# A change to a kernel

A Trainium2 kernel in raw Bass. Each change is traced through the code before it is run; then its result is given, and at the end why.

## The inputs

From the reference program:

~~~python
D_MODEL = 1024
BATCH = 1
SEQ = 256
DEPTH = 1
DEC_BATCH = 1
DEC_SEQ = 1024
PAST_LEN = 128
D_A = 1024
A_CHUNK = 128
A_GROUPS = 8
A_GROUP_DIM = D_A // A_GROUPS
D_B = 1024
B_HEAD_DIM = 128
B_HEADS = D_B // B_HEAD_DIM
B_CHUNK = 16
N_EXPERTS = 16
EXPERT_FF = 1024
CAPACITY_FACTOR = 2
EPS = 1e-6
SPLIT_SIZES = (D_A, D_A, D_B, D_B, D_B, D_B, D_B, D_MODEL, D_MODEL)
D_IN = 2 * D_A + 5 * D_B + 2 * D_MODEL
kernel_name = "hybrid_gmlp_hgrn2_ec_encoder"
_drawn_inputs = setup_inputs
def setup_inputs(seed: int = 0) -> dict:
    key = jax.random.key(seed)
    ks = jax.random.split(key, 20)
    f32 = jnp.float32
    def nrm(k, shape, scale):
        return jax.random.normal(k, shape, f32) * scale
    return {
        'x_prompt': nrm(ks[0], (BATCH, SEQ, D_MODEL), 1.0),
        'x_sample': nrm(ks[1], (DEC_BATCH, DEC_SEQ, D_MODEL), 1.0),
        'norm1_g': 1.0 + nrm(ks[2], (DEPTH, D_MODEL), 0.02),
        'w_in': nrm(ks[3], (DEPTH, D_MODEL, D_IN), D_MODEL ** -0.5),
        'a_vnorm_g': 1.0 + nrm(ks[4], (DEPTH, D_A), 0.02),
        'a_spatial_w': nrm(ks[5], (DEPTH, A_GROUPS, A_CHUNK, A_CHUNK), A_CHUNK ** -0.5),
        'a_spatial_b': 1.0 + nrm(ks[6], (DEPTH, A_GROUPS, A_CHUNK), 0.02),
        'b_lb_logits': 1.0 + nrm(ks[7], (2, DEPTH, D_B), 0.1),
        'b_onorm_g': 1.0 + nrm(ks[8], (DEPTH, B_HEAD_DIM), 0.02),
        'w_branch_a': nrm(ks[9], (DEPTH, D_A, D_MODEL), D_A ** -0.5),
        'w_branch_b': nrm(ks[10], (DEPTH, D_B, D_MODEL), D_B ** -0.5),
        'w_out': nrm(ks[11], (DEPTH, D_MODEL, D_MODEL), D_MODEL ** -0.5),
        'norm2_g': 1.0 + nrm(ks[12], (DEPTH, D_MODEL), 0.02),
        'w_router': nrm(ks[13], (DEPTH, D_MODEL, N_EXPERTS), D_MODEL ** -0.5),
        'w_exp_gate': nrm(ks[14], (DEPTH, N_EXPERTS, D_MODEL, EXPERT_FF), D_MODEL ** -0.5),
        'w_exp_up': nrm(ks[15], (DEPTH, N_EXPERTS, D_MODEL, EXPERT_FF), D_MODEL ** -0.5),
        'w_exp_down': nrm(ks[16], (DEPTH, N_EXPERTS, EXPERT_FF, D_MODEL), EXPERT_FF ** -0.5),
        'final_g': 1.0 + nrm(ks[17], (D_MODEL,), 0.02),
    }
def setup_inputs(seed=0):
    import zlib
    import numpy as np
    out = dict(_drawn_inputs(seed))
    spreads = {}
    factors = {'a_vnorm_g': 5.754,
     'a_spatial_b': 5.931,
     'b_onorm_g': 4.906,
     'norm2_g': 3.549,
     'final_g': 2.871}
    for name, (base, spread) in spreads.items():
        noise = np.random.default_rng([zlib.crc32(name.encode()), seed]).standard_normal(out[name].shape)
        drawn = base * np.exp(spread * noise) if base else spread * noise
        out[name] = __import__('jax').numpy.asarray(drawn.astype(out[name].dtype))
    for name, factor in factors.items():
        out[name] = (out[name] * factor).astype(out[name].dtype)
    return out
~~~

## The kernel

This version passes the check below. Parts that the changes do not touch are left out, as marked.

~~~python
import math
from contextlib import ExitStack, contextmanager
import concourse.bass as bass
from concourse import mybir
F32 = mybir.dt.float32
F32R = mybir.dt.float32r
U32 = mybir.dt.uint32
U8 = mybir.dt.uint8
ALU = mybir.AluOpType
ACT = mybir.ActivationFunctionType
AX = mybir.AxisListType
P = 128
D = 1024
KC = D // P
T_PROMPT = 256
T_SAMPLE = 1024
T = T_PROMPT + T_SAMPLE
NT = T // P
NT_PROMPT = T_PROMPT // P
GROUPS = D // P
HEADS = D // P
NE = 16
CAP_S = 2 * T_SAMPLE // NE
CAP_P = 2 * T_PROMPT // NE
SLOTS = CAP_S + CAP_P
# ... lines 26 to 32 left out
TILE = 32
INNER = 6
CREDIT = 8
HG_GATES = 4
COL_U, COL_V, COL_Q, COL_I, COL_ZF, COL_ZB, COL_GO, COL_GA, COL_GB = (j * D for j in range(9))
# ... lines 38 to 40 left out
class Stage:
# ... lines 42 to 57 left out
    def sb(self, name, shape, dt=F32):
        return self.ctx.enter_context(self.nc.sbuf_tensor(f"{self.name}_{name}", shape, dt))
    def next_address(self):
        return (self.nc.sbuf_base + 31) // 32 * 32
    def over(self, name, shape, at):
        return self.nc.alloc_sbuf_tensor_at(f"{self.name}_{name}", shape, F32, offset=at)
# ... lines 64 to 73 left out
        before, Stage.used = Stage.used, []
# ... lines 75 to 82 left out
def weight_buffers(st, i, with_raw=True):
    raw = st.sb(f"w_raw{i}", [P, KC, P]) if with_raw else None
    return raw, st.sb(f"w_hi{i}", [P, KC, P], F32R), st.sb(f"w_lo{i}", [P, KC, P], F32R)
class WeightStream:
    def __init__(self, st, per, first_tile=None, cuts=EVEN):
        self.st, self.per = st, per
# ... lines 89 to 97 left out
        self.raw, self.hi, self.lo = ([x] for x in first_tile)
        for i in range(1, ring):
            raw, hi, lo = weight_buffers(st, i, i < 2)
# ... lines 101 to 105 left out
        self.hi_ready = st.sem("w_hi_ready")
        self.lo_ready = st.sem("w_lo_ready")
# ... lines 108 to 121 left out
    def split_hi(self, nc, act, r, t):
        rs = self.raw_slot[t]
        s, back = self.place(r, t)
        n = self.per * r + t - back
        turn = self.raw_slot.count(rs) * r + self.raw_slot[:t + 1].count(rs)
        act.wait_ge(self.group_done, self.parts * (n + 1 + CREDIT))
        act.wait_ge(self.loaded[rs], 16 * turn)
        nc.scalar.activation(self.hi[s][:], self.raw[rs][:], ACT.Copy).then_inc(self.hi_ready, 1)
    def split_lo(self, nc, pool, r, t):
        rs, s = self.raw_slot[t], self.place(r, t)[0]
        pool.wait_ge(self.hi_ready, self.per * r + t + 1 + CREDIT)
        nc.gpsimd.tensor_tensor(self.lo[s][:], self.raw[rs][:], self.hi[s][:].bitcast(F32),
                                ALU.subtract).then_inc(self.lo_ready, 1)
    def multiply(self, nc, pe, r, t, part, x_hi, x_lo, rows=None):
# ... lines 136 to 167 left out
def norm_in(nc, C, x_prompt, x_sample, norm1_g, b_lb_logits, b_onorm_g, a_vnorm_g, h_hi, h_lo, next_tile):
    PAIRS = NT // 2
    with Stage(nc, "n1") as st:
# ... lines 171 to 178 left out
        w_loaded, w_hi_ready, w_lo_ready = (st.sem(n) for n in ("w_loaded", "w_hi_ready", "w_lo_ready"))
# ... lines 180 to 249 left out
    C.ident = st.sb("ident", [P, P])
    C.ones = st.sb("ones", [P, P])
    C.eps = st.sb("eps", [P, 1])
    C.mask = st.sb("mask", [P, INNER, TILE], U8)
    C.lb = st.sb("lb", [P, 2, HEADS])
    C.one_minus_lb = st.sb("one_minus_lb", [P, 2, HEADS])
    C.onorm = st.sb("onorm", [P, 1])
    C.vnorm = st.sb("vnorm", [P, GROUPS])
def constants(nc, C, b_lb_logits, b_onorm_g, a_vnorm_g, load_ahead):
    with Stage(nc, "const") as s:
        logits = s.sb("logits", [P, 2, HEADS])
        top, expo, prob = (s.sb(n, [P, 2, HEADS]) for n in ("top", "expo", "prob"))
# ... lines 262 to 322 left out
    return bass.AP(tensor=ap.tensor, offset=ap.offset + t0, ap=[list(ap.ap[0]), [2 * b, n // (2 * b)], [row + b, 2], [1, b]])
def over(ap, n):
    return ap.unsqueeze(2).broadcast_to([P, ap.shape[1], n])
def hgrn2(nc, C, w_in, h_hi, h_lo, yb_dram, sg_dram, next_tiles):
    order = (COL_Q, COL_ZF, COL_ZB, COL_I, COL_GO)
    TQ, TZF, TZB, TI, TGO = range(5)
    with Stage(nc, "hg") as st:
        W = WeightStream(st, len(order), C.first_tile)
        GATES = len(next_tiles) - 1
# ... lines 332 to 353 left out
        def partners(j, c, i):
# ... lines 355 to 357 left out
            first = i * TILE // b % 2 == 0
# ... lines 359 to 380 left out
        def sp_round(sp, r, done, first=False):
# ... lines 382 to 467 left out
        def pe_step(pe, g, j):
            if j == DIAG:
# ... lines 470 to 472 left out
                for c in range(NT):
                    for i in range(P // TILE):
                        own, dst = slice(c * P + i * TILE, c * P + (i + 1) * TILE), inner_out(j)[i * TILE:(i + 1) * TILE, c, :]
                        nc.tensor.matmul(dst, K_odd[:, own], q[:, own], start=True, stop=False)
                    for i in range(P // TILE):
                        own, dst = slice(c * P + i * TILE, c * P + (i + 1) * TILE), inner_out(j)[i * TILE:(i + 1) * TILE, c, :]
                        mm = nc.tensor.matmul(dst, K_rest[:, own], q[:, own], start=False, stop=True)
            elif j <= LEVELS:
# ... lines 481 to 487 left out
                for c in range(NT):
                    for i in range(P // TILE):
# ... lines 490 to 492 left out
                        dst = inner_out(j)[rows, c, :] if at is None else Gc[rows, c, at]
# ... lines 494 to 580 left out
        def k_level(eng, ops, g, j):
# ... lines 582 to 588 left out
            for i in range(n):
                F, tot = ((f_f, tot_f), (f_b, tot_b))[i % 2]
                total = total_of(F, tot, j - 1).rearrange("p (m n) -> p m n", n=n)[:, :, i ^ 1]
                dst = new if i in (0, 3) else rest
# ... lines 593 to 743 left out
def gmlp(nc, C, w_in, w_s, b_s, h_hi, h_lo, ya_dram, next_tile):
    PER, ROUNDS = 2, GROUPS // 2
    with Stage(nc, "gm") as st:
# ... lines 747 to 800 left out
        def pool_v_round(pool, r):
            for t in range(PER):
# ... lines 803 to 806 left out
                src = v[:, bass.ds(n, 1), :].rearrange("p a t -> p (a t)")
# ... lines 808 to 843 left out
        def act_u_round(act, i):
            for t in range(PER):
# ... lines 846 to 850 left out
                nc.scalar.activation(wsT[t][:], turned, ACT.Copy).then_inc(s["wsT_ready"], 1)
                act.wait_ge(s["ya_ready"], n - 1 + CREDIT)
                act_move(act, ROUNDS + i, t)
        def dve_u_round(dve, i):
            for t in range(PER):
# ... lines 856 to 859 left out
                nc.vector.tensor_tensor(chunks(vn[t][:]), vg, over(rstd[:], P), ALU.mult).then_inc(s["vn_ready"], 1)
# ... lines 861 to 869 left out
        with st.block() as block:
# ... lines 871 to 917 left out
            def _(dve):
# ... lines 919 to 923 left out
                nc.vector.tensor_reduce(var[:], ssq[:].rearrange("p g c -> p c g"), AX.X, ALU.add).then_inc(s["rstd_ready"], 1)
# ... lines 925 to 931 left out
class RowSplit:
    def __init__(self, st, src, ring, parts, hi, lo):
        self.src, self.ring, self.hi, self.lo = src, ring, hi, lo
# ... lines 935 to 938 left out
    def load(self, sp):
        for i, (k, c) in enumerate(self.pieces):
# ... lines 941 to 945 left out
            sp.dma_start(self.ring[b], self.src[k * P:(k + 1) * P, c]).then_inc(self.loaded[b], 16)
    def split_hi(self, nc, act, i):
        k, c = self.pieces[i]
        b = i % len(self.ring)
        act.wait_ge(self.loaded[b], 16 * (i // len(self.ring) + 1))
        nc.scalar.activation(self.hi[:, k, c], self.ring[b], ACT.Copy).then_inc(self.hi_ready, 1)
    def split_lo(self, eng, ops, parity, done, start=0, stop=None):
        for i, (k, c) in enumerate(self.pieces):
            if i % 2 == parity and start <= i < (stop or len(self.pieces)):
                eng.wait_ge(self.hi_ready, i + 1)
                ops.tensor_tensor(self.lo[:, k, c], self.ring[i % len(self.ring)], self.hi[:, k, c].bitcast(F32),
                                  ALU.subtract).then_inc(done, 1)
# ... lines 958 to 962 left out
def merge(nc, C, name, w_in, col_gate, w_branch, y_dram, m_in, m_out, h_hi, h_lo, next_tile):
    PER = 2
    GATE, BRANCH = 0, 1
    with Stage(nc, name) as st:
# ... lines 967 to 976 left out
        def sp_tail(sp, r):
# ... lines 978 to 981 left out
            sp.dma_start(m_out[bass.ds(r * P, P), :], m[:]).then_inc(s["m_stored"], 16)
        def sp_prev(sp, r):
            if adds:
                sp.wait_ge(s["added"], W.parts * (r + CREDIT))
                st.stand(sp)
                sp.dma_start(m_prev[:], m_in[bass.ds(r * P, P), :]).then_inc(s["m_prev_loaded"], 16)
# ... lines 988 to 1071 left out
def mix_route(nc, C, w_in, w_branch, w_out, y_dram, sg_dram, m_in, x_prompt, x_sample, norm2_g, w_router, x3, h2, w_first, h_hi, h_lo):
    ORDER = tuple(range(NT_PROMPT, NT)) + tuple(range(NT_PROMPT))
    NS = NT - NT_PROMPT
    HALF = D // 2
    WAVES_S, WAVES_P = CAP_S // 8, CAP_P // 8
    XR, HR = 4, 3
    GATES = KC - HG_GATES
# ... lines 1079 to 1081 left out
    with Stage(nc, "mx") as st:
# ... lines 1083 to 1123 left out
        ssq, var, std, rstd, top, total, inv = (piece(spare, 5 * P + i * NT, NT) for i in range(7))
# ... lines 1125 to 1131 left out
        first, second = small(2, NE), small(2, NE)
        flip = small(P)
        wins, best = (piece(own_m_prev, 2 * D + P + i * NE, NE) for i in range(2))
        assert at[0] <= 3 * D
# ... lines 1136 to 1143 left out
        s = {n: st.sem(n) for n in (
            "t_hi_ready", "t_lo_ready", "y_hi_ready", "y_lo_ready", "y_late_hi", "y_late_lo", "sg_loaded", "group_done", "gate_moved", "branch_moved", "added",
            "loaded", "w_hi_ready", "w_lo_ready", "m_hi_ready", "m_lo_ready", "wo_done", "x2_ready",
# ... lines 1147 to 1153 stand in the diff
        y_loaded = [st.sem(f"y_loaded{i}") for i in range(KEPT)]
        w_loaded = [st.sem(f"w_loaded{i}") for i in range(3)]
# ... lines 1156 to 1161 left out
        def sp_tile(sp, n):
# ... lines 1163 to 1165 left out
            src = cols(w_in, COL_GB + (HG_GATES + n) * P) if n < GATES else cols(w_branch, (n - GATES) * P)
            sp.dma_start(w_raw[n % 2][:], src).then_inc(t_loaded[n % 2], 16)
# ... lines 1168 to 1181 left out
        def sp_w(sp, k):
            if k >= 3:
                sp.wait_ge(s["w_lo_ready"], k - 2)
# ... lines 1185 to 1195 left out
        def sp_store(sp, i):
# ... lines 1197 to 1199 left out
            sp.dma_start(rows(h2, ORDER[i]), h[i % HR]).then_inc(h_stored[i % HR], 16)
        def act_tile(act, n):
# ... lines 1202 to 1206 left out
            nc.scalar.activation(w_hi[n % 2][:], w_raw[n % 2][:], ACT.Copy).then_inc(s["t_hi_ready"], 1)
# ... lines 1208 to 1210 left out
        def act_y(act, k):
            act.wait_ge(y_loaded[k], 16)
            nc.scalar.activation(y_hi(k), y_raw[k], ACT.Copy).then_inc(s["y_hi_ready"], 1)
# ... lines 1214 to 1216 left out
        def act_y_late(act, part, k):
# ... lines 1218 to 1221 left out
            nc.scalar.activation(y_hi(k)[:, c], y_raw[k % KEPT][:, c], ACT.Copy).then_inc(s["y_late_hi"], 1)
# ... lines 1223 to 1243 left out
        def act_w(act, k):
# ... lines 1245 to 1249 left out
            nc.scalar.activation(o_hi(k), o_raw[k % 3], ACT.Copy).then_inc(s["w_hi_ready"], 1)
        def dve_w(dve, k):
            dve.wait_ge(s["w_hi_ready"], k + 1)
            nc.vector.tensor_tensor(o_lo(k), o_raw[k % 3], o_hi(k).bitcast(F32), ALU.subtract).then_inc(s["w_lo_ready"], 1)
# ... lines 1254 to 1260 left out
        def act_m(act, i):
            if i >= NT:
                return
            if i >= 2:
                act.wait_ge(s["wo_done"], i - 1)
# ... lines 1266 to 1268 left out
            nc.scalar.activation(m_hi[i % 2][:], tokens(i), ACT.Copy).then_inc(s["m_hi_ready"], 1)
# ... lines 1270 to 1293 left out
        def pe_wo(pe, i, between):
# ... lines 1295 to 1298 left out
            for k in range(KC):
                if i == 0:
                    pe.wait_ge(s["w_lo_ready"], k + 1)
# ... lines 1302 to 1305 left out
                if k == KC - 1:
                    mm.then_inc(s["wo_done"], 1)
# ... lines 1308 to 1338 left out
        def pe_aff_p(pe):
            pe.wait_ge(s["prob_ready"], 2)
            pe.wait_ge(s["aff_ready"], 1)
            for t in range(NT_PROMPT):
                mm = nc.tensor.transpose(affT_p[:, t * P:(t + 1) * P], prob_p[:, t, :], C.ident[:])
            mm.then_inc(s["aff_turned"], 1)
        def act_norm(act, i):
            act.wait_ge(s["x2_ready"], i + 1)
            if i >= HR:
                act.wait_ge(h_stored[i % HR], 16 * (i // HR))
                act.wait_ge(s["h_turned"], i - HR + 1)
            nc.scalar.activation(h[i % HR], x[i % XR][:], ACT.Square, accum_out=ssq[:, i:i + 1]).then_inc(s["ssq_ready"], 1)
            act.wait_ge(s["var_ready"], i + 1)
            nc.scalar.activation(std[:, i:i + 1], var[:, i:i + 1], ACT.Sqrt).then_inc(s["std_ready"], 1)
        def act_turned(act, i):
# ... lines 1354 to 1356 left out
            nc.scalar.activation(hT[i % 2][:], turned[:], ACT.Copy).then_inc(s["hT_ready"], 1)
        def act_partial(act, i):
# ... lines 1359 to 1361 left out
            nc.scalar.activation(partial[:], quads, ACT.Copy).then_inc(s["partial_ready"], 1)
# ... lines 1363 to 1365 left out
        def dve_add(dve, i):
            dve.wait_ge(s["wo_done"], i + 1)
# ... lines 1368 to 1372 left out
        def dve_norm(dve, i):
# ... lines 1374 to 1380 left out
            if i >= HR:
                dve.wait_ge(h_stored[i % HR], 16 * (i // HR))
                dve.wait_ge(s["h_turned"], i - HR + 1)
# ... lines 1384 to 1386 left out
        def dve_softmax(dve, n, ts, last):
# ... lines 1388 to 1391 left out
            nc.vector.tensor_reduce(top[:, ts], logits[:, ts, :], AX.X, ALU.max).then_inc(s["top_ready"], 1)
            dve.wait_ge(s["top_ready"], n + 1)
            nc.vector.tensor_tensor(shifted[:, ts, :], logits[:, ts, :], wide(top), ALU.subtract).then_inc(s["shifted_ready"], 1)
            dve.wait_ge(s["exp_ready"], n + 1)
            nc.vector.tensor_reduce(total[:, ts], expo[:, ts, :], AX.X, ALU.add).then_inc(s["total_ready"], 1)
# ... lines 1397 to 1415 left out
        def merge_halves(dve):
            for n, add in enumerate((0.0, float(HALF_S))):
                dve.wait_ge(s["list_turned"], n + 1)
                nc.vector.tensor_copy(first[:, n, :], o[0][n][:, 0:NE]).then_inc(s["merge_step"], 1)
                nc.vector.tensor_scalar(second[:, n, :], o[0][n][:, NE:2 * NE], add, None, ALU.add).then_inc(s["merge_step"], 1)
            dve.wait_ge(s["flipped"], 1)
            dve.wait_ge(s["merge_step"], 4)
            nc.vector.tensor_tensor(wins[:], first[:, 0, :], flipped[:, 0:NE], ALU.is_ge).then_inc(s["merge_step"], 1)
            nc.vector.tensor_tensor(C.gate_s[:], first[:, 0, :], flipped[:, 0:NE], ALU.max)
            nc.vector.tensor_copy(best[:], flipped[:, NE:2 * NE]).then_inc(s["merge_step"], 1)
            dve.wait_ge(s["merge_step"], 5)
            nc.vector.tensor_copy(wins_mask[:], wins[:]).then_inc(s["merge_step"], 1)
# ... lines 1428 to 1434 stand in the diff
                sp_tile(sp, 1)
                for k in range(KEPT):
# ... lines 1437 to 1460 left out
                sp.wait_ge(s["w_lo_ready"], KC)
                sp.dma_start(gain, norm2_g.broadcast_to([P, D])).then_inc(s["loaded"], 16)
                for i in range(NT):
                    if i + XR - 1 < NT:
                        sp_x(sp, i + XR - 1)
                    if i == 1:
                        for r, src in zip(first_raw, w_first):
                            sp.dma_start(r, src).then_inc(s["raw_loaded"], 16)
# ... lines 1469 to 1471 left out
                for i in range(NT - HR, NT):
                    sp.wait_ge(h_stored[i % HR], 16 * (i // HR + 1))
                sp.wait_ge(s["raw_loaded"], 16 * len(first_raw))
            @block.scalar
            def _(act):
# ... lines 1477 to 1498 left out
                for i in range(NT):
# ... lines 1500 to 1503 left out
                    if i == NS - 1:
                        act_exp(act, 0, slice(0, NS))
                act_exp(act, 1, slice(NS, NT))
            @block.gpsimd
            def _(pool):
# ... lines 1509 to 1512 left out
                pool.wait_ge(s["wo_done"], 1)
                nc.gpsimd.affine_select(out=flip_part[:], in_=C.ones[:], compare_op=ALU.is_ge, fill=0.0, base=1 - CAP_S,
                                        pattern=[[1, P]], channel_multiplier=1).then_inc(s["flip_half"], 1)
# ... lines 1516 to 1521 stand in the diff
                    pe_tile(pe, n)
                for i in range(NT):
                    between = {}
                    if i == NS:
                        between = {3: lambda: pe_turn(pe, NS - 1), 5: lambda: pe_quads(pe, NS - 1), 6: lambda: pe_logits(pe, NS - 1)}
                    elif i:
                        between = {4: lambda: pe_turn(pe, i - 1), 6: lambda: pe_quads(pe, i - 1), KC - 1: lambda: pe_logits(pe, i - 1)}
                    if i == NS + 1:
                        between[0] = lambda: pe_aff_s(pe)
                    pe_wo(pe, i, between)
# ... lines 1532 to 1544 stand in the diff
                    mm = nc.tensor.matmul(o[1][1][j * CAP_P:(j + 1) * CAP_P, 0:NE], val_p[:], C.ident[0:NE, 0:NE], start=True, stop=True)
                mm.then_inc(s["list_turned"], 1)
            @block.vector
            def _(dve):
# ... lines 1549 to 1560 left out
                nc.vector.tensor_reduce(pick[:], C.ident[:].rearrange("p (j e) -> p e j", j=4)[:, 0:NE, :],
                                        AX.X, ALU.add).then_inc(s["pick_ready"], 1)
# ... lines 1563 to 1569 left out
                dve_softmax(dve, 0, slice(0, NS), NS)
                dve_add(dve, NS)
# ... lines 1572 to 1574 left out
                for w in range(WAVES_S):
                    wave(dve, aff_s[:], val_s, idx_s, w, 0)
                    if w == 1:
                        dve_norm(dve, NS)
                    if w == 6:
                        dve_add(dve, NS + 1)
                    if w == 8:
# ... lines 1582 to 1587 stand in the diff
                dve.wait_ge(s["aff_ready"], 2)
                for w in range(WAVES_P):
# ... lines 1590 to 1596 stand in the diff
                nc.vector.tensor_copy(C.gate_p[:], o[1][1][:, 0:NE])
def gate_half(w_g, half):
    return w_g[0, half * D // 2:(half + 1) * D // 2, :].rearrange("(k p) n -> p k n", p=P)
def experts(nc, C, h2, x3, w_g, w_u, w_d, final_g, y_prompt, y_sample):
    WIDTH = 512
    G0, G1, U0, U1, D0, D1 = range(6)
    PIECES = 6
    UNITS = 4
# ... lines 1605 to 1625 stand in the diff
        h_hi, h_lo = st.sb("h_hi", [P, KC, CAP_S], F32R), st.sb("h_lo", [P, KC, CAP_S], F32R)
        xT_p, hT_p = st.sb("xT_p", [P, KC, CAP_P]), st.sb("hT_p", [P, KC, CAP_P])
# ... lines 1628 to 1632 left out
        out_p2, H_p = prompt_bank[:, 0:2, :], prompt_bank[:, 2:4, :]
        H = st.ps("H", [P, 4, P])
# ... lines 1635 to 1641 stand in the diff
        FINAL = [raw[n // 4][:, n % 4, :] for n in range(NT)]
        fin_s, fin_p, fin_junk, fin_gain = raw[2][:, 2, :], raw[3][0:CAP_P, 0, :], raw[2][:, 3, :], x_s
        last_x_s, last_x_p = raw[3][:, 1, :], raw[3][0:CAP_P, 2, :]
        fin_junk_p = raw[3][0:CAP_P, 3, :]
        f_ssq, f_var, f_std, f_rstd = (st.sb(f"f_{n}", [P, NT + 3]) for n in ("ssq", "var", "std", "rstd"))
        f = {n: st.sem(f"f_{n}") for n in ("gain_loaded", "ssq_ready", "var_ready", "std_ready", "rstd_ready", "y_ready", "y_stored",
                                          "last_s", "last_p", "sum_s", "sum_p", "rows_s", "rows_p")}
# ... lines 1649 to 1652 left out
        def sp_final(sp):
            sp.wait_ge(s["prompt_done"], 3 * (NE - 1) + 1)
            sp.wait_ge(s["added_s"], 16 * (NE - 1))
            sp.wait_ge(s["added_p"], 16 * (NE - 1))
            for n in range(NT):
                if n == 8:
                    sp.wait_ge(s["prompt_done"], 3 * (NE - 1) + 2)
# ... lines 1660 to 1665 left out
        def act_square(act, n):
            act.wait_ge(f_loaded[n], 16)
            if n == 0:
                act.wait_ge(s["prompt_done"], 3 * (NE - 1) + 2)
# ... lines 1670 to 1687 left out
        def pool_last(pool):
# ... lines 1689 to 1693 left out
            pool.wait_ge(s["prompt_done"], 3 * (NE - 1) + 2)
            nc.gpsimd.indirect_dma_start(last_x_s, None, x3[1], bass.IndirectOffsetOnAxis(ap=out_s[:], axis=0)).then_inc(f["last_s"], 16)
            nc.gpsimd.indirect_dma_start(last_x_p, None, x3[0], bass.IndirectOffsetOnAxis(ap=out_p[:], axis=0)).then_inc(f["last_p"], 16)
            pool.wait_ge(f["y_stored"], 16 * NT)
            pool.wait_ge(f["y_ready"], NT + 1)
            nc.gpsimd.indirect_dma_start(y_prompt[0], bass.IndirectOffsetOnAxis(ap=out_p[:], axis=0), fin_p, None).then_inc(f["rows_p"], 16)
            pool.wait_ge(f["y_ready"], NT + 2)
            nc.gpsimd.indirect_dma_start(y_sample[0], bass.IndirectOffsetOnAxis(ap=out_s[:], axis=0), fin_s, None).then_inc(f["rows_s"], 16)
            pool.wait_ge(f["last_s"], 16)
            pool.wait_ge(f["rows_p"], 16)
            pool.wait_ge(f["rows_s"], 16)
        def act_last_p(act):
            act.wait_ge(f["sum_p"], 1)
            act.wait_ge(f["ssq_ready"], NT)
            nc.scalar.activation(fin_junk_p, fin_p, ACT.Square, accum_out=f_ssq[0:CAP_P, NT:NT + 1]).then_inc(f["ssq_ready"], 1)
# ... lines 1709 to 1725 left out
        def sp_load(sp, q):
# ... lines 1727 to 1729 left out
            if e:
                last = (PIECES * (e - 1) + 2 * m + 1) * UNITS + 2 * half + 1
                sp.wait_ge(s["w_lo_ready"], last + 1)
                sp.wait_ge(s["prompt_done"], 3 * (e - 1) + m + 1)
            w, r = (w_g, w_u, w_d)[m], half * D // 2
            sp.dma_start(raw[q % RAW][:], w[e, r:r + D // 2, :].rearrange("(k p) n -> p k n", p=P)).then_inc(loaded[q % RAW], 16)
        def raw_at(p, k):
            return raw[p // 2 * 2 + k // 4], k % 4, p % 2 * WIDTH
        def unit(u):
            q, i = divmod(u, UNITS)
            src, k, c = raw_at(q % PIECES, 2 * i)
            return src[:, k:k + 2, c:c + WIDTH], q // PIECES, q % PIECES // 2 * 2 + i // 2
        def split_hi(act, u):
            if u >= LAST:
                return
            src, e, r = unit(u)
            if u >= RING:
                act.wait_ge(s["unit_done"], u - RING + 1)
            if e or r >= PRE:
                act.wait_ge(loaded[r], 16 * (e + (r >= PRE)))
            nc.scalar.activation(w_hi[u % RING][:], src, ACT.Copy).then_inc(s["w_hi_ready"], 1)
        def split_lo(eng, ops, u):
            if u >= LAST:
                return
            src = unit(u)[0]
            eng.wait_ge(s["w_hi_ready"], u + 1)
            ops.tensor_tensor(w_lo[u % RING][:], src, w_hi[u % RING][:].bitcast(F32), ALU.subtract).then_inc(s["w_lo_ready"], 1)
        def x_bank(b):
            ks = slice(BANKX * b, min(BANKX * b + BANKX, KC))
# ... lines 1759 to 1768 stand in the diff
                dve.wait_ge(s["x_hi_ready"], 3 * e + b + 1)
                nc.vector.tensor_tensor(x_lo[:, ks, :], src[:, :, 0:CAP_S], x_hi[:, ks, :].bitcast(F32),
                                        ALU.subtract).then_inc(s["x_lo_ready"], 1)
        def sample_done(eng, q):
            eng.wait_ge(s["unit_done"], UNITS * (q + 1))
# ... lines 1774 to 1779 left out
        def act_gate_p(act, e):
            act.wait_ge(s["prompt_done"], 3 * e + 1)
# ... lines 1782 to 1791 left out
        def dve_h_p(dve, e):
            dve.wait_ge(s["prompt_done"], 3 * e + 2)
# ... lines 1794 to 1797 left out
        def act_h(act, e, half):
            n = 2 * e + half
            act.wait_ge(s["h_turned"], n + 1)
            nc.scalar.activation(h_hi[:, 4 * half:4 * half + 4, :], H[:], ACT.Copy).then_inc(s["h_hi_ready"], 1)
        def dve_turned_h(dve, e, half):
            n, ks = 2 * e + half, slice(4 * half, 4 * half + 4)
            dve.wait_ge(s["h_hi_ready"], n + 1)
            nc.vector.tensor_tensor(h_lo[:, ks, :], H[:], h_hi[:, ks, :].bitcast(F32), ALU.subtract).then_inc(s["h_lo_ready"], 1)
        def dve_turned_h_p(dve, e):
            dve.wait_ge(s["h_p_turned"], e + 1)
            nc.vector.tensor_copy(hT_p[:], H_p.rearrange("p a (k c) -> p (a k) c", c=CAP_P)).then_inc(s["h_p_ready"], 1)
# ... lines 1809 to 1815 left out
        def act_y_p(act, e):
            act.wait_ge(s["prompt_done"], 3 * e + 3)
# ... lines 1818 to 1825 left out
        def act_expert(act, e):
            last = e == NE - 1
            for p in range(PIECES):
                for i in range(UNITS):
                    if i == 0:
                        if p == G0 and e:
                            act_y(act, e - 1, 1)
                        if p in (G1, U0):
                            act_gate(act, e, p - G1)
# ... lines 1835 to 1840 left out
                    split_hi(act, (PIECES * e + p) * UNITS + i + AHEAD)
                    if (p, i) == (U0, 0):
# ... lines 1843 to 1848 stand in the diff
                            if n:
                                act_root(act, n - 1)
# ... lines 1851 to 1855 left out
        def dve_expert(dve, e):
            for p in range(PIECES):
                for i in range(UNITS):
                    if (p, i) in ((U1, 0), (D0, 0)):
                        dve_h(dve, e, p - U1)
                    if (p, i) in ((U1, 2), (D0, 2)):
                        dve_turned_h(dve, e, p - U1)
# ... lines 1863 to 1870 stand in the diff
                        dve_x(dve, e + 1)
                    if e == NE - 1 and (p, i) in FINAL_AT:
# ... lines 1873 to 1878 left out
            if e == NE - 1:
                dve_scale(dve, NT - 1, FINAL[NT - 1])
                dve_last_p(dve)
                dve_variance(dve, NT, CAP_P)
                dve_last_s(dve, 1)
                dve_scale(dve, NT, fin_p, CAP_P)
# ... lines 1885 to 1895 stand in the diff
                pool.wait_ge(s["added_p"], 16 * e)
            nc.gpsimd.tensor_copy(out_s[:], col_s[:, e:e + 1])
# ... lines 1898 to 1901 left out
            nc.gpsimd.indirect_dma_start(x3[1], bass.IndirectOffsetOnAxis(ap=out_s[:], axis=0), y_s[:], None,
                                         compute_op=ALU.add).then_inc(s["added_s"], 16)
            nc.gpsimd.indirect_dma_start(x3[0], bass.IndirectOffsetOnAxis(ap=out_p[:], axis=0), y_p, None,
                                         compute_op=ALU.add).then_inc(s["added_p"], 16)
        def pool_expert(pool, e):
            if e:
# ... lines 1908 to 1914 stand in the diff
            pe.wait_ge(s["h_made"], 2 * e + half + 1)
            if half or not first:
                pe.wait_ge(s["h_lo_ready"], 2 * e + half)
            for k in range(4):
                mm = nc.tensor.transpose(H[:, k, :], h[:, k * P:(k + 1) * P], C.ident[:])
            mm.then_inc(s["h_turned"], 1)
        def pe_turn_h_p(pe, e):
            pe.wait_ge(s["h_p_made"], e + 1)
# ... lines 1923 to 1940 stand in the diff
            elif p == D0:
                pe.wait_ge(s["gated"], 2 * e + 2)
            elif p == D1:
                pe.wait_ge(s["h_made"], 2 * e + 1)
            elif not first:
# ... lines 1946 to 1949 left out
        def pe_prompt_free(pe, e, m, first):
# ... lines 1951 to 1957 left out
        def pe_units(pe, e, p, i, first):
            slot, bank = (p * UNITS + i) % RING, p % BANKS
            hi, lo = (h_hi, h_lo) if is_down(p) else (x_hi, x_lo)
            pe.wait_ge(s["w_lo_ready"], LAST // NE * e + p * UNITS + i + 1)
# ... lines 1962 to 1970 left out
            mm.then_inc(s["unit_done"], 1)
        def pe_prompt(pe, e, m, first):
            pe_prompt_free(pe, e, m, first)
            if m == 0:
                pe.wait_ge(s["x_p_ready"], 3 * e + 3)
            for p in (2 * m, 2 * m + 1):
                for k in range(KC):
                    src, rk, c = raw_at(p, k)
                    for j in range(QUADS):
                        mm = nc.tensor.matmul(out_p2[j * CAP_P:(j + 1) * CAP_P, p % 2, :], (hT_p if m == 2 else xT_p)[:, k, :],
                                              src[:, rk, c + j * P:c + (j + 1) * P], start=(k == 0), stop=(k == KC - 1))
            mm.then_inc(s["prompt_done"], 1)
        def pe_expert(pe, e, first=False, last=False):
            pe.wait_ge(s["x_lo_ready"], 3 * e + 3)
            for p in range(PIECES):
                if last and p == D1:
                    pe_prompt(pe, e, 2, first)
                for i in range(UNITS):
                    if (p, i) == (U1, 2):
                        pe_turn_h(pe, e, 0, first)
                    if (p, i) == (D0, 2):
                        pe_turn_h(pe, e, 1, first)
# ... lines 1993 to 1998 stand in the diff
        with st.block() as block:
            @block.sync
            def _(sp):
                for q in range(NE * PIECES):
                    sp_load(sp, q)
# ... lines 2004 to 2019 stand in the diff
            @block.tensor
            def _(pe):
                pe_turn_x(pe, 0, True)
                pe_expert(pe, 0, first=True)
                with pe.Fori(1, NE - 1) as e:
                    pe_expert(pe, e)
# ... lines 2026 to 2033 stand in the diff
    class C:
        pass
# ... lines 2036 to 2040 left out
    h2 = scratch("h2_prompt", (T_PROMPT, D)), scratch("h2_sample", (T_SAMPLE, D))
    w_in, w_g = I["w_in"][0], I["w_exp_gate"][0]
# ... lines 2043 to 2048 stand in the diff
            h_hi = st.sb("h_hi", [P, KC, T], F32R)
            h_lo = st.sb("h_lo", [P, KC, T], F32R)
            C.first_tile = weight_buffers(st, 0)
            norm_in(nc, C, I["x_prompt"], I["x_sample"], I["norm1_g"], I["b_lb_logits"], I["b_onorm_g"],
                    I["a_vnorm_g"], h_hi, h_lo, cols(w_in, COL_V))
            gmlp(nc, C, w_in, I["a_spatial_w"][0], I["a_spatial_b"][0], h_hi, h_lo, ya, cols(w_in, COL_GA))
# ... lines 2055 to 2060 stand in the diff
        top.sb("raw_home", [P, KC, D])
        experts(nc, C, h2, x3, w_g, I["w_exp_up"][0], I["w_exp_down"][0], I["final_g"], y_prompt, y_sample)
        top.clear_all()
# ... lines 2064 to 2083 left out
~~~

## The check

Each version is built for the chip and then run in the instruction-level simulator with its race detector on. The run must end, and the outputs must be finite and agree with the reference within bounds. A version can fail by a data race, a semaphore race, a deadlock, NaN or inf, wrong values, a read of memory that it has not written, or a refusal by the build. The simulator fills memory that was never written with NaN and refuses most reads of bytes that still belong to an earlier tile.

## Change 1, to the kernel above

~~~diff
--- before.py
+++ after.py
@@ -1147,7 +1147,7 @@
             "ssq_ready", "var_ready", "std_ready", "rstd_ready", "h_ready", "h_turned", "hT_ready", "quads_ready", "partial_ready", "logits_ready", "wr_cleared", "pick_ready",
             "top_ready", "shifted_ready", "exp_ready", "total_ready", "inv_ready", "prob_ready", "aff_turned", "aff_ready",
             "max_found", "index_found", "replaced", "listed", "listed_p", "list_turned", "flip_half", "flip_ready", "merge_step", "flipped",
-            "raw_loaded")}
+            "raw_loaded", "col_ready", "cur_copied", "first_gathered")}
         x3_stored = [st.sem(f"x3_stored{i}") for i in range(XR)]
         h_stored = [st.sem(f"h_stored{i}") for i in range(HR)]
         t_loaded = [st.sem(f"t_loaded{i}") for i in range(2)]
@@ -1428,7 +1428,16 @@
             dve.wait_ge(s["merge_step"], 7)
             nc.vector.copy_predicated(best[:], wins_mask[:], first[:, 1, :]).then_inc(s["merge_step"], 1)
             dve.wait_ge(s["merge_step"], 8)
-            nc.vector.tensor_copy(C.col_s[:], best[:])
+            nc.vector.tensor_copy(C.col_s[:], best[:]).then_inc(s["col_ready"], 1)
+        C.first_gathered = s["first_gathered"]
+        def pool_first_rows(pool):
+            pool.wait_ge(s["wo_done"], NT)
+            pool.wait_ge(s["col_ready"], 1)
+            nc.gpsimd.tensor_copy(C.cur[:], C.col_s[:, 0:1]).then_inc(s["cur_copied"], 1)
+            pool.wait_ge(s["cur_copied"], 1)
+            for i in range(NS - HR, NS):
+                pool.wait_ge(h_stored[i % HR], 16 * (i // HR + 1))
+            nc.gpsimd.indirect_dma_start(C.x_s[:], None, h2[1], bass.IndirectOffsetOnAxis(ap=C.cur[:], axis=0)).then_inc(C.first_gathered, 16)
         with st.block() as block:
             @block.sync
             def _(sp):
@@ -1516,6 +1525,7 @@
                 pool.wait_ge(s["flip_half"], 1)
                 nc.gpsimd.affine_select(out=flip[:], in_=flip_part[:], compare_op=ALU.is_ge, fill=0.0, base=CAP_S - 1,
                                         pattern=[[-1, P]], channel_multiplier=-1).then_inc(s["flip_ready"], 1)
+                pool_first_rows(pool)
             @block.tensor
             def _(pe):
                 for n in range(TILES):
@@ -1532,13 +1542,13 @@
                 pe_turn(pe, NT - 1)
                 pe_quads(pe, NT - 1)
                 pe_logits(pe, NT - 1)
-                pe_aff_p(pe)
                 pe.wait_ge(s["listed"], 1)
                 nc.tensor.transpose(o[0][0][:, 0:2 * NE], val_s[:], C.ident[0:2 * NE, 0:2 * NE]).then_inc(s["list_turned"], 1)
                 nc.tensor.transpose(o[0][1][:, 0:2 * NE], idxf_s[:], C.ident[0:2 * NE, 0:2 * NE]).then_inc(s["list_turned"], 1)
                 pe.wait_ge(s["flip_ready"], 1)
                 pe.wait_ge(s["merge_step"], 4)
                 nc.tensor.matmul(flipped, flip[:], second[:].rearrange("p a e -> p (a e)"), start=True, stop=True).then_inc(s["flipped"], 1)
+                pe_aff_p(pe)
                 pe.wait_ge(s["listed_p"], 1)
                 nc.tensor.transpose(o[1][0][0:CAP_P, 0:NE], idxf_p[:], C.ident[0:NE, 0:NE]).then_inc(s["list_turned"], 1)
                 for j in range(P // CAP_P):
@@ -1582,6 +1592,7 @@
                         dve_norm(dve, NS + 1)
                 dve.wait_ge(s["index_found"], WAVES_S)
                 nc.vector.tensor_copy(idxf_s[:], idx_s[:]).then_inc(s["listed"], 1)
+                merge_halves(dve)
                 dve_softmax(dve, 1, slice(NS, NT), NT)
                 dve.wait_ge(s["aff_turned"], 2)
                 nc.vector.tensor_copy(aff_p[:], affT_p).then_inc(s["aff_ready"], 1)
@@ -1590,7 +1601,6 @@
                     wave(dve, aff_p[:], val_p, idx_p, w, WAVES_S)
                 dve.wait_ge(s["index_found"], WAVES_S + WAVES_P)
                 nc.vector.tensor_copy(idxf_p[:], idx_p[:]).then_inc(s["listed_p"], 1)
-                merge_halves(dve)
                 dve.wait_ge(s["list_turned"], 3)
                 nc.vector.tensor_copy(C.col_p[:], o[1][0][0:CAP_P, 0:NE])
                 dve.wait_ge(s["list_turned"], 4)
@@ -1605,21 +1615,23 @@
     QUADS = P // CAP_P
     RAW, RING, BANKS = 6, 8, 3
     AHEAD, DVE_AHEAD = 7, 6
+    BEFORE_X = 3
     BANKX = 3
     LAST = NE * PIECES * UNITS
-    def lo_by_pool(u):
-        return u < AHEAD
     def is_down(p):
         return p >= D0
     with Stage(nc, "ex") as st:
         gate_s, gate_p, col_s, col_p = C.gate_s, C.gate_p, C.col_s, C.col_p
         PRE = len(C.raw)
-        cur_s, cur_p = st.sb("cur_s", [P, 1], U32), st.sb("cur_p", [CAP_P, 1], U32)
+        raw = C.raw + [st.sb(f"raw{PRE}", [P, KC // 2, D])]
+        assert st.next_address() == C.x_at
+        st.sb("x_home", [P, D])
+        raw += [st.sb(f"raw{p}", [P, KC // 2, D]) for p in range(PRE + 1, RAW)]
+        cur_s, cur_p = C.cur, st.sb("cur_p", [CAP_P, 1], U32)
         out_s, out_p = st.sb("out_s", [P, 1], U32), st.sb("out_p", [CAP_P, 1], U32)
-        raw = C.raw + [st.sb(f"raw{p}", [P, KC // 2, D]) for p in range(PRE, RAW)]
         w_hi = [st.sb(f"w_hi{i}", [P, 2, WIDTH], F32R) for i in range(RING)]
         w_lo = [st.sb(f"w_lo{i}", [P, 2, WIDTH], F32R) for i in range(RING)]
-        x_s, rows_p = st.sb("x_s", [P, D]), st.sb("rows_p", [2 * CAP_P, D])
+        x_s, rows_p = C.x_s, st.sb("rows_p", [2 * CAP_P, D])
         x_p, y_p = rows_p[0:CAP_P, :], rows_p[CAP_P:, :]
         last_y_p = x_p
         x_hi, x_lo = st.sb("x_hi", [P, KC, CAP_S], F32R), st.sb("x_lo", [P, KC, CAP_S], F32R)
@@ -1635,7 +1647,7 @@
         X = st.ps("X", [P, 3, 512])
         s = {n: st.sem(n) for n in (
             "cur_ready", "gathered_s",
-            "gathered_p", "x_turned", "x_hi_ready", "x_lo_ready", "x_p_ready", "w_hi_ready", "w_lo_ready", "unit_done", "prompt_done",
+            "gathered_p", "x_turned", "x_p_turned", "x_hi_ready", "x_lo_ready", "x_p_ready", "w_hi_ready", "w_lo_ready", "unit_done", "prompt_done",
             "gated", "gated_p", "h_made", "h_p_made", "h_turned", "h_p_turned", "h_hi_ready", "h_lo_ready", "h_p_ready", "y_s_moved", "y_p_moved", "out_ready",
             "added_s", "added_p")}
         loaded = [st.sem(f"loaded{p}") for p in range(RAW)]
@@ -1759,10 +1771,18 @@
             return ks, X[:, b, 0:(ks.stop - ks.start) * SLOTS].rearrange("p (k c) -> p k c", c=SLOTS)
         def act_x(act, e):
             act.wait_ge(s["x_turned"], e + 1)
+            if e:
+                act.wait_ge(s["x_p_turned"], e + 1)
+            for b in range(3):
+                ks, src = x_bank(b)
+                if e:
+                    nc.scalar.activation(xT_p[:, ks, :], src[:, :, CAP_S:], ACT.Copy).then_inc(s["x_p_ready"], 1)
+                nc.scalar.activation(x_hi[:, ks, :], src[:, :, 0:CAP_S], ACT.Copy).then_inc(s["x_hi_ready"], 1)
+        def act_first_x_p(act):
+            act.wait_ge(s["x_p_turned"], 1)
             for b in range(3):
                 ks, src = x_bank(b)
                 nc.scalar.activation(xT_p[:, ks, :], src[:, :, CAP_S:], ACT.Copy).then_inc(s["x_p_ready"], 1)
-                nc.scalar.activation(x_hi[:, ks, :], src[:, :, 0:CAP_S], ACT.Copy).then_inc(s["x_hi_ready"], 1)
         def dve_x(dve, e):
             for b in range(3):
                 ks, src = x_bank(b)
@@ -1843,6 +1863,8 @@
                         act_gate_p(act, e)
                     if (p, i) == (D0, 2) and not last:
                         act_x(act, e + 1)
+                    if (p, i) == (G1, 3) and e == 0:
+                        act_first_x_p(act)
                     if last and (p, i) in FINAL_AT:
                         for n in FINAL_AT[p, i]:
                             act_square(act, n)
@@ -1863,8 +1885,7 @@
                     if (p, i) == (D0, 2):
                         dve_turned_h_p(dve, e)
                     u = (PIECES * e + p) * UNITS + i + DVE_AHEAD
-                    if not lo_by_pool(u):
-                        split_lo(dve, nc.vector, u)
+                    split_lo(dve, nc.vector, u)
                     if (p, i) == (D0, 0):
                         dve_h_p(dve, e)
                     if (p, i) == (D0, 2) and e < NE - 1:
@@ -1885,11 +1906,15 @@
                 dve_variance(dve, NT + 1)
                 dve_scale(dve, NT + 1, fin_s)
         def pool_gather(pool, e):
-            nc.gpsimd.tensor_copy(cur_s[:], col_s[:, e:e + 1])
+            if e:
+                nc.gpsimd.tensor_copy(cur_s[:], col_s[:, e:e + 1])
             nc.gpsimd.tensor_copy(cur_p[:], col_p[:, e:e + 1]).then_inc(s["cur_ready"], 1)
             pool.wait_ge(s["cur_ready"], e + 1)
-            nc.gpsimd.indirect_dma_start(x_s[:], None, h2[1], bass.IndirectOffsetOnAxis(ap=cur_s[:], axis=0)).then_inc(s["gathered_s"], 16)
+            if e:
+                nc.gpsimd.indirect_dma_start(x_s[:], None, h2[1], bass.IndirectOffsetOnAxis(ap=cur_s[:], axis=0)).then_inc(s["gathered_s"], 16)
             nc.gpsimd.indirect_dma_start(x_p, None, h2[0], bass.IndirectOffsetOnAxis(ap=cur_p[:], axis=0)).then_inc(s["gathered_p"], 16)
+        def sample_rows(e):
+            return (s["gathered_s"], 16 * e) if e else (C.first_gathered, 16)
         def pool_add(pool, e):
             if e:
                 pool.wait_ge(s["added_s"], 16 * e)
@@ -1908,7 +1933,8 @@
                 pool_add(pool, e - 1)
             if e < NE - 1:
                 pool.wait_ge(s["x_turned"], e + 1)
-                pool.wait_ge(s["gathered_s"], 16 * (e + 1))
+                pool.wait_ge(s["x_p_turned"], e + 1)
+                pool.wait_ge(*sample_rows(e))
                 pool.wait_ge(s["gathered_p"], 16 * (e + 1))
                 pool_gather(pool, e + 1)
         def pe_turn_h(pe, e, half, first):
@@ -1923,18 +1949,24 @@
             for a in range(2):
                 mm = nc.tensor.transpose(H_p[:, a, :], h_p[:, a, :], C.ident[:])
             mm.then_inc(s["h_p_turned"], 1)
+        x_dst = [X[:, k // BANKX, (k % BANKX) * SLOTS:(k % BANKX + 1) * SLOTS] for k in range(KC)]
         def pe_turn_x(pe, e, first):
-            pe.wait_ge(s["gathered_s"], 16 * e + 16)
-            pe.wait_ge(s["gathered_p"], 16 * e + 16)
-            if not first:
+            if first:
+                pe.wait_ge(C.first_gathered, 16)
+            else:
+                pe.wait_ge(s["gathered_s"], 16 * e)
+                pe.wait_ge(s["gathered_p"], 16 * e + 16)
                 pe.wait_ge(s["x_lo_ready"], 3 * e)
                 pe.wait_ge(s["x_p_ready"], 3 * e)
-            dst = [X[:, k // BANKX, (k % BANKX) * SLOTS:(k % BANKX + 1) * SLOTS] for k in range(KC)]
             for k in range(KC):
-                nc.tensor.transpose(dst[k][:, 0:CAP_S], x_s[:, k * P:(k + 1) * P], C.ident[:])
+                mm = nc.tensor.transpose(x_dst[k][:, 0:CAP_S], x_s[:, k * P:(k + 1) * P], C.ident[:])
+            mm.then_inc(s["x_turned"], 1)
+        def pe_turn_x_p(pe, e, first):
+            if first:
+                pe.wait_ge(s["gathered_p"], 16)
             for k in range(KC):
-                mm = nc.tensor.transpose(dst[k][:, CAP_S:], x_p[:, k * P:(k + 1) * P], C.ident[0:CAP_P, 0:CAP_P])
-            mm.then_inc(s["x_turned"], 1)
+                mm = nc.tensor.transpose(x_dst[k][:, CAP_S:], x_p[:, k * P:(k + 1) * P], C.ident[0:CAP_P, 0:CAP_P])
+            mm.then_inc(s["x_p_turned"], 1)
         def pe_bank_free(pe, e, p, first):
             if p == U1:
                 pe.wait_ge(s["gated"], 2 * e + 1)
@@ -1993,6 +2025,9 @@
                         pe_turn_h_p(pe, e)
                         if not last:
                             pe_turn_x(pe, e + 1, False)
+                            pe_turn_x_p(pe, e + 1, False)
+                    if first and (p, i) == (G1, 3):
+                        pe_turn_x_p(pe, e, True)
                     pe_units(pe, e, p, i, first)
                 if p % 2 and not (last and p == D1):
                     pe_prompt(pe, e, p // 2, first)
@@ -2004,16 +2039,16 @@
                 sp_final(sp)
             @block.scalar
             def _(act):
-                for u in range(AHEAD):
+                for u in range(BEFORE_X):
                     split_hi(act, u)
                 act_x(act, 0)
+                for u in range(BEFORE_X, AHEAD):
+                    split_hi(act, u)
                 for e in range(NE):
                     act_expert(act, e)
             @block.gpsimd
             def _(pool):
                 pool_gather(pool, 0)
-                for u in range(AHEAD):
-                    split_lo(pool, nc.gpsimd, u)
                 for e in range(NE):
                     pool_expert(pool, e)
                 pool_last(pool)
@@ -2026,8 +2061,11 @@
                 pe_expert(pe, NE - 1, last=True)
             @block.vector
             def _(dve):
+                for u in range(BEFORE_X - 1):
+                    split_lo(dve, nc.vector, u)
                 dve_x(dve, 0)
-                dve.wait_ge(s["w_lo_ready"], AHEAD)
+                for u in range(BEFORE_X - 1, DVE_AHEAD):
+                    split_lo(dve, nc.vector, u)
                 for e in range(NE):
                     dve_expert(dve, e)
 def build(nc, I, y_prompt, y_sample):
@@ -2043,6 +2081,7 @@
     with Stage(nc, "all") as top:
         constant_buffers(C, top)
         C.gate_s, C.gate_p = top.sb("gate_s", [P, NE]), top.sb("gate_p", [P, NE])
+        C.cur = top.sb("cur", [P, 1], U32)
         C.col_s, C.col_p = top.sb("col_s", [P, NE], U32), top.sb("col_p", [CAP_P, NE], U32)
         with Stage(nc, "trunk") as st:
             C.h_at = st.next_address()
@@ -2055,6 +2094,8 @@
             merge(nc, C, "ma", w_in, COL_GA, I["w_branch_a"][0], ya, None, m_a, h_hi, h_lo, cols(w_in, COL_Q))
             hgrn2(nc, C, w_in, h_hi, h_lo, yb, sg, [cols(w_in, COL_GB + r * P) for r in range(HG_GATES + 1)])
             C.raw = [top.over(f"raw{p}", [P, KC // 2, D], C.h_at + 4 * p * KC // 2 * D) for p in range(2)]
+            C.x_at = C.h_at + 4 * 3 * KC // 2 * D
+            C.x_s = top.over("x_s", [P, D], C.x_at)
             mix_route(nc, C, w_in, I["w_branch_b"][0], I["w_out"][0], yb, sg, m_a, I["x_prompt"], I["x_sample"],
                       I["norm2_g"], I["w_router"][0], x3, h2, [gate_half(w_g, p) for p in range(2)], h_hi, h_lo)
         assert top.next_address() == C.h_at
~~~

### Trace

1. Hunks in diff order.
 - Three semaphores join stage `mx`: `col_ready`, `cur_copied`, `first_gathered`.
 - The `C.col_s` copy increments `col_ready`. New `pool_first_rows` copies column 0 to `C.cur` and gathers sample rows of `h2[1]` into `C.x_s`. It is called at the end of the Pool program.
 - On PE, `pe_aff_p` moves below the `flipped` matmul. On Vector, `merge_halves` moves above softmax 1.
 - In `experts`, raw2, `x_home`, raw3.. are laid out in that order; `cur_s` and `x_s` become `C.cur` and `C.x_s`; `lo_by_pool` goes.
 - `x_p_turned` is new. The X transposes split into sample and prompt parts, and expert 0's prompt part moves to (G1, 3).
 - The Scalar, Pool and Vector prologues are reordered.
 - `build` makes `C.cur`, `C.x_at` and `C.x_s`.

2. Addresses. `C.x_at = C.h_at + 4 * 3 * KC // 2 * D` is h_at + 49152. In `experts`, `raw_home` takes 8*1024*4 = 32768 bytes from h_at. raw2 takes 4*1024*4 = 16384, so the next address is h_at + 49152 and the assert holds. No `st.sb` call now precedes raw2. `x_home` then holds exactly the 4096 bytes of `C.x_s`, so no other `ex` buffer lands there. The total is unchanged: `x_home` replaces the old `x_s`, and `cur` moves to the outer stage.

3. Do those bytes still serve `mx` when the gather writes? `h_hi` covers offsets 0 to 40960 and `h_lo` 40960 to 81920, so the target lies in old `h_lo`. `pool.wait_ge(s["wo_done"], NT)` waits for 10, which pe_wo reaches after its last product. That covers projection operands placed there. The overlay lines of `mx` are left out, so other occupants cannot be checked; no printed line puts one at this offset.

4. Are all sample rows of `h2` in DRAM at the gather? NS = 8 and HR = 3, so the waits are i = 5: `h_stored[2]` >= 32; i = 6: `h_stored[0]` >= 48; i = 7: `h_stored[1]` >= 48. Could partial increments of the store for i = 9 fill slot 0's 48? Before rewriting slot 0 at i = 9, Scalar and Vector wait for `16 * (i // HR)` = 48, and the store follows that. Store 6 is thus whole before store 9 starts; the same holds for 5 and 8 on slot 2. The stores of i = 8 and 9 go to `h2[0]`. The DMA page's warning about mixed counts does not bite.

5. The index. `C.col_s` is written with `.then_inc(s["col_ready"], 1)` and Pool waits for 1. The copy into `C.cur` increments `cur_copied`, and Pool waits before the DMA. Operands are SBUF U32 tensors, legal for Pool. The source comes from `best`, finished at `merge_step` 8.

6. Does the moved merge make a cycle? Vector signals `listed`, then merge waits for `list_turned` 1 and 2. PE reaches `listed` after `pe_logits(NT - 1)`, whose norm Vector ran by wave 8. PE turns both lists, waits for `merge_step` 4 and issues `flipped`. Vector finishes merge and enters softmax 1, which leads to `prob_ready` 2; only then does PE pass `pe_aff_p`. Later `list_turned` 3 and 4 follow `listed_p`. No cycle appears.

7. Storage under that swap. If `affT_p` shared a bank with `flipped` or `o[0]`, PE's write would follow `prob_ready` 2, behind merge's semaphore chain. The reader `nc.vector.tensor_tensor(C.gate_s[:], ... flipped ...)` has no increment of its own, but ScalarE/VectorE queues are strict FIFO and the next instruction's increment is awaited. `first`, `second` and `flip` come from `small`, while `wins` and `best` are pieces of `own_m_prev`; whether they overlap live prompt logits is decided on left-out lines.

8. Lo splitting for expert 0. Scalar makes hi 0, 1, 2, then `act_x(0)`, then 3 to 6. Vector does lo 0, 1, then `dve_x(0)`, then 2 to 5; `dve_expert` begins at 0 + 6. Every unit is covered once. Does Scalar block Vector? `act_x(0)` needs only `x_turned` 1, which PE gives after `C.first_gathered`. Units 0 to 6 lie in raw 0 and 1, below PRE = 2, so no load is needed. One engine now increments `w_lo_ready`, so the deleted `dve.wait_ge(s["w_lo_ready"], AHEAD)` guards nothing still needed. Slot reuse begins at u = 8, guarded by `unit_done`.

9. X banks for expert 0. Does PE's late prompt write collide with readers of the same three banks? `pe_expert` first waits for `x_lo_ready` 3; each of those follows a Scalar x_hi read and is itself the Vector read's completion. All sample reads are over by (G1, 3). A bank holds 3*160 = 480 columns of 512. `act_first_x_p` waits for `x_p_turned` 1, then gives `x_p_ready` 3, which `pe_prompt` for m = 0 awaits.

10. Does (G1, 3) deadlock? Scalar's unit there is 4 + 3 + 7 = 14, needing `unit_done` 7, that is unit 6, which PE issued just before. PE needs `gathered_p` 16 from `pool_gather(0)`, which Pool starts with. Pool at e = 0 then waits for `x_p_turned` 1 and proceeds.

11. Middle and last trips. For expert 1, PE waits for `gathered_s` 16, the first increment of that semaphore; `gathered_p` 32; `x_lo_ready` 3; and `x_p_ready` 3. For expert 15 the counts are 240, 256, 45, 45. Pool's e = 14 trip waits for 15 on both turn counts and 224 sample increments before regathering, so `x_s` and `C.cur` are free. `act_x(e)` for e > 0 waits on both turns, so Vector's reads also follow all PE writes to X.

12. Across stages. `first_gathered` is created in `mx` and not awaited there, then awaited by PE and Pool in `ex`. Would a clear at the stage boundary lose or race it? The printed `before, Stage.used = Stage.used, []` hints at bookkeeping, but what it clears and when is left out. If it clears `mx` semaphores on entering `ex`, the result is a hang or a semaphore race. No printed line shows such a clear; `top.clear_all()` stands after `experts`. This remains open.

13. Weighing. Every printed order closes. The riskiest new access is the gather into `C.x_s`, which `wo_done` NT and the three `h_stored` waits cover, with `first_gathered` 16 before the reads. Left-out overlays and the semaphore's life across stages remain as risks. The forecast is that the version passes, with a hang or semaphore race over `first_gathered` as the main alternative.

Verdict before the run: it passes the check (chance of passing: 62 in 100).

### Result

The version passed the check. It also gave the right result on a Trainium2 chip.

## Why change 1 passed

A near version failed with a data race:

~~~text
PsumBankConflict: PSUM bank conflict (core 0): Activation READ(ex_X) and the earlier PE WRITE(ex_X) both use PSUM bank 5, partitions 0-31, and nothing orders them: the earlier instruction is PE instruction #12057 and engine Activation is only synchronized with PE instructions through #12054.
Prior Instruction I-17128 :  PE Matmult out=[dt.float32@ex_X_set+448:[[1536, 128], [1, 32]]] in=[dt.float32@all_ident_set:[[128, 32], [1, 32]], dt.float32@ex_rows_p_set+256:[[1024, 32], [1, 128]]] start_tensor_calc=True stop_tensor_calc=True is_transpose=True tile_size=(32, 128) tile_position=(0, 0) 
[cut]
~~~

From that version to this one:

~~~diff
--- before.py
+++ after.py
@@ -1772,9 +1772,13 @@
         def act_x(act, e):
             act.wait_ge(s["x_turned"], e + 1)
+            if e:
+                act.wait_ge(s["x_p_turned"], e + 1)
             for b in range(3):
                 ks, src = x_bank(b)
+                if e:
+                    nc.scalar.activation(xT_p[:, ks, :], src[:, :, CAP_S:], ACT.Copy).then_inc(s["x_p_ready"], 1)
                 nc.scalar.activation(x_hi[:, ks, :], src[:, :, 0:CAP_S], ACT.Copy).then_inc(s["x_hi_ready"], 1)
-        def act_x_p(act, e):
-            act.wait_ge(s["x_p_turned"], e + 1)
+        def act_first_x_p(act):
+            act.wait_ge(s["x_p_turned"], 1)
             for b in range(3):
                 ks, src = x_bank(b)
@@ -1860,7 +1864,6 @@
                     if (p, i) == (D0, 2) and not last:
                         act_x(act, e + 1)
-                        act_x_p(act, e + 1)
                     if (p, i) == (G1, 3) and e == 0:
-                        act_x_p(act, 0)
+                        act_first_x_p(act)
                     if last and (p, i) in FINAL_AT:
                         for n in FINAL_AT[p, i]:
@@ -1953,12 +1956,13 @@
             else:
                 pe.wait_ge(s["gathered_s"], 16 * e)
+                pe.wait_ge(s["gathered_p"], 16 * e + 16)
                 pe.wait_ge(s["x_lo_ready"], 3 * e)
+                pe.wait_ge(s["x_p_ready"], 3 * e)
             for k in range(KC):
                 mm = nc.tensor.transpose(x_dst[k][:, 0:CAP_S], x_s[:, k * P:(k + 1) * P], C.ident[:])
             mm.then_inc(s["x_turned"], 1)
         def pe_turn_x_p(pe, e, first):
-            pe.wait_ge(s["gathered_p"], 16 * e + 16)
-            if not first:
-                pe.wait_ge(s["x_p_ready"], 3 * e)
+            if first:
+                pe.wait_ge(s["gathered_p"], 16)
             for k in range(KC):
                 mm = nc.tensor.transpose(x_dst[k][:, CAP_S:], x_p[:, k * P:(k + 1) * P], C.ident[0:CAP_P, 0:CAP_P])
~~~

The change lets the sample transposes of X signal before the prompt transposes, yet both write the same three PSUM banks: each bank takes up to 3*160 columns, sample and prompt columns side by side. The skill's PSUM page says two engines may not touch one bank and 32-partition quadrant at once, whichever columns they use.

For e > 0 the order is held by `act.wait_ge(s["x_p_turned"], e + 1)`, which precedes every Scalar read of X. Vector's lo reads wait for `x_hi_ready`, so they follow too. For expert 0 the sample reads run earlier, and `pe.wait_ge(s["x_lo_ready"], 3 * e + 3)` in `pe_expert` ends them before the prompt transposes at (G1, 3).

The near version's `act_x` waited only for `x_turned`. The message names a PE transpose of `ex_rows_p` into `ex_X+448`, which is 2*160+128, the prompt columns of k = 2. PE is known to Scalar only through #12054, while the write is #12057. Likely #12054 is the last sample transpose and the reader is the `x_hi` copy of a later expert; the shown text does not name the reader's line.

Before the change one `x_turned` increment followed the last prompt transpose, so that single wait covered both parts.

The trace in hindsight. The forecast was right. Steps 9 and 11 decided it: step 9 shows expert 0's sample reads finished before the late prompt writes, and step 11 states that "`act_x(e)` for e > 0 waits on both turns", the very wait whose lack raced in the near version. The closing step still ranked the gather into `C.x_s` as the riskiest access, ahead of the shared X banks. Step 12's doubt about a clear of `first_gathered`, and the overlay doubts of steps 3 and 7, rested on left-out lines; the passing run shows none of them breaking this version.

To carry over. When one PE completion signal is split in two and both groups write the same PSUM banks, check that each reader of either group's columns is ordered against the other group's writes as well, on the first trip and on later trips separately.
